# A change to a kernel

A Trainium2 kernel in raw Bass. Each change is traced through the code before it is run; then its result is given, and at the end why.

## The inputs

From the reference program:

~~~python
D_MODEL = 1024
BATCH = 1
SEQ = 256
DEPTH = 1
MIX_WIDTH = D_MODEL
MLA_WIDTH = MIX_WIDTH // 2
RET_WIDTH = MIX_WIDTH - MLA_WIDTH
MLA_HEADS = 4
MLA_NOPE_DIM = 128
MLA_ROPE_DIM = 64
MLA_QK_DIM = MLA_NOPE_DIM + MLA_ROPE_DIM
MLA_V_DIM = MLA_WIDTH // MLA_HEADS
MLA_Q_RANK = 256
MLA_KV_RANK = 128
Q_BLOCK = 128
RET_HEADS = 4
RET_HEAD_DIM = RET_WIDTH // RET_HEADS
RET_CHUNK = 128
MEM_TOKENS = 256
CROSS_HEADS = 4
CROSS_HEAD_DIM = D_MODEL // CROSS_HEADS
N_GROUPS = 4
EXPERTS_PER_GROUP = 8
N_EXPERTS = N_GROUPS * EXPERTS_PER_GROUP
TOP_K = 2
EXPERT_FF = 256
ROPE_BASE = 10000.0
EPS = 1e-6
NEG_INF = -1e30
IN_SPLITS = (MLA_Q_RANK, MLA_KV_RANK, MLA_ROPE_DIM, RET_WIDTH, RET_WIDTH, RET_WIDTH, RET_WIDTH)
IN_COLS = sum(IN_SPLITS)
DEPTH_2 = 2
HEAD_DIM = 64
FOX_HEADS = 8
FOX_WIDTH = FOX_HEADS * HEAD_DIM
POOL_GROUPS = 4
POOL_WINDOWS = (2, 4, 8, 16)
POOL_WIDTH = D_MODEL - FOX_WIDTH
POOL_GROUP_DIM = POOL_WIDTH // POOL_GROUPS
RWKV_HEADS = D_MODEL // HEAD_DIM
def setup_inputs(seed=0):
    out = dict(first_inputs(seed))
    for name, value in second_inputs(seed + 1).items():
        if name != "x":
            out[name + "_2"] = value
    return out
def setup_inputs(seed=0):
    import zlib
    import numpy as np
    out = dict(_drawn_inputs(seed))
    spreads = {}
    factors = {'mla_q_norm_g': 7.082,
     'mla_kv_norm_g': 8.0,
     'mla_q_qk_g': 8.0,
     'mla_k_qk_g': 8.0,
     'ret_gn_g': 13.815,
     'cross_norm_g': 8.0,
     'mem_norm_g': 4.01,
     'cross_q_qk_g': 4.271,
     'cross_k_qk_g': 4.673,
     'hy_f_bias_2': 21.808,
     'hy_q_gain_2': 118.944,
     'hy_k_gain_2': 123.4,
     'rw_k_k_2': 200.0,
     'rw_ln_b_2': 200.0,
     'moe_norm_g': 8.0,
     'router_b_group': 8.0,
     'router_b_expert': 8.0,
     'ffn_norm_2': 3.246,
     'hy_pool_scale_2': 33.063,
     'rw_w0_2': 3.654,
     'rw_w1_2': 8.0,
     'rw_w2_2': 8.0,
     'rw_a0_2': 2.776,
     'rw_a1_2': 3.354,
     'rw_a2_2': 3.321,
     'rw_k_a_2': 20.662,
     'rw_r_k_2': 2.979,
     'rw_ln_w_2': 44.842}
    for name, (base, spread) in spreads.items():
        noise = np.random.default_rng([zlib.crc32(name.encode()), seed]).standard_normal(out[name].shape)
        drawn = base * np.exp(spread * noise) if base else spread * noise
        out[name] = __import__('jax').numpy.asarray(drawn.astype(out[name].dtype))
    for name, factor in factors.items():
        out[name] = (out[name] * factor).astype(out[name].dtype)
    return out
~~~

## The kernel

This version passes the check below. Parts that the changes do not touch are left out, as marked.

~~~python
import itertools
from contextlib import ExitStack
import numpy as np
import concourse.bass as bass
from concourse import mybir
F32 = mybir.dt.float32
R32 = mybir.dt.float32r
I32 = mybir.dt.int32
ALU = mybir.AluOpType
ACT = mybir.ActivationFunctionType
AX = mybir.AxisListType
P = 128
S = 256
T = S // P
D = 1024
KD = D // P
EPS = 1e-6
NEG = -1e30
QR, KVR, RD, RW = 256, 128, 64, 512
H, ND, VD = 4, 128, 128
QK = ND + RD
IN1 = QR + KVR + RD + 4 * RW
G, EPG, FF = 4, 8, 256
FH, HD, FW = 8, 64, 512
# ... lines 25 to 47 left out
    half = 64
# ... lines 49 to 91 left out
    out, at = [], 0
# ... lines 93 to 107 left out
def build(nc, out, phases="ABCDEFGO", **A):
    ctx = ExitStack()
    with ctx:
# ... lines 111 to 123 left out
        def sem(name):
            if name not in sems:
                sems[name] = ctx.enter_context(nc.semaphore(name))
            return sems[name]
# ... lines 128 to 136 left out
        full = {r: sem(f"full_{r}") for r in RINGS}
        moved = {r: sem(f"moved_{r}") for r in RINGS}
# ... lines 139 to 141 left out
        def fill(pe, ring, name):
            n, size = filled[ring], len(RINGS[ring])
            filled[ring] += 1
            jobs[name] = (ring, n)
            if n >= size:
                pe.wait_ge(moved[ring], n - size + 1)
            return RINGS[ring][n % size]
        def take(eng, ring, name):
            n = taken[ring]
            assert jobs[name] == (ring, n), (name, jobs[name], ring, n)
            taken[ring] += 1
            eng.wait_ge(full[ring], n + 1)
            return RINGS[ring][n % len(RINGS[ring])]
        def peek(eng, name):
            ring, n = jobs[name]
            eng.wait_ge(full[ring], n + 1)
            return RINGS[ring][n % len(RINGS[ring])]
        def await_moved(eng, *names):
            need = {}
            for name in names:
                ring, n = jobs[name]
                need[ring] = max(need.get(ring, 0), n + 1)
            for ring, n in need.items():
                eng.wait_ge(moved[ring], n)
# ... lines 166 to 169 left out
        SLOT, SLOTS, MORE = 2048, 8, 5
# ... lines 171 to 179 left out
        def slot_view(slots, parts, kt, cols, as_rounded=False):
# ... lines 181 to 195 left out
        fence = {}
        def unit(name, src, kt, cols, parts=P, slot=None, pieces=None):
# ... lines 198 to 205 left out
        def weights(pe, name, last_job=None):
            n = unit_at[name]
            _, _, slots, value = units[n]
            pe.wait_ge(arrived[slots[0]], value)
            if last_job is not None:
                released[n] = last_job
            return unit_view(name)
        def stream(sp, names):
            for name in names:
# ... lines 215 to 224 left out
                if slots[0] >= SLOTS or name.startswith("f1"):
                    for job in fence.get(name.split(".")[0], ()):
                        ring, k = jobs[job if job in jobs else "cols"]
                        sp.wait_ge(full[ring], k + 1)
                for src, dst in pieces:
                    sp.dma_start(unit_view(name) if dst is None else dst, src).then_inc(arrived[slots[0]], 16)
        def linear_units(name, w, n_cols, k=D):
            kt = k // P
            for c in range(0, n_cols, 512):
                w_ = min(512, n_cols - c)
                step = max(1, min(kt, SLOT // w_))
# ... lines 236 to 256 stand in the diff
                n[0] += 1
# ... lines 258 to 260 left out
        X = sb("X", [P, T, D])
# ... lines 262 to 265 left out
        stat = sb("stat", [P, 256])
# ... lines 267 to 269 left out
        EXTRA = 12288
        work = sb_both("work", WORK)
# ... lines 272 to 274 left out
        ident = C("ident")
        def col(name, n, i=0):
            return cols[:, COL[name] + i:COL[name] + i + n]
        def view(at, *shape, as_rounded=False):
            n = int(np.prod(shape))
            assert at + n <= WORK, (at, n)
            v = rounded("work", at, n) if as_rounded else work[:, at:at + n]
            if len(shape) == 2:
                v = v.rearrange("p (a b) -> p a b", a=shape[0])
            elif len(shape) == 3:
                v = v.rearrange("p (a b c) -> p a b c", a=shape[0], b=shape[1])
            elif len(shape) == 4:
                v = v.rearrange("p (a b c d) -> p a b c d", a=shape[0], b=shape[1], c=shape[2])
            return v
        def view_r(at, *shape):
            return view(at, *shape, as_rounded=True)
        def bc(ap, n, axis):
            v = ap.unsqueeze(axis)
            shape = list(v.shape)
            shape[axis] = n
            return v.to_broadcast(shape)
        hT = view(0, KD, S)
        mixT = view(2048, KD, S)
        xn = view(4096, T, D)
        sq = xn
# ... lines 300 to 305 stand in the diff
                    ready(t)
                nc.scalar.activation(sq[:, t], src[:, t], ACT.Square,
                                     accum_out=stat[:, dst_stat + t:dst_stat + t + 1]).then_inc(sem(f"ss_{u}"), 1)
                act.wait_ge(sem(f"rstd_{u}"), t + 1)
                to, x_ = xn[:, t], src[:, t]
# ... lines 311 to 314 left out
        def rsqrt(pool, dst, src, n, mul, eps, done):
            links["pool"](nc.gpsimd.tensor_scalar(dst, src, mul, eps, ALU.mult, ALU.add))
            nc.gpsimd.tensor_tensor(dst, dst, neghalf[:, 0:n], ALU.pow).then_inc(done, 1)
# ... lines 318 to 322 left out
        def norm_pe(pe, u, xn=xn, tiles=range(T), ring="D"):
            for t in tiles:
                pe.wait_ge(sem(f"xn_{u}"), t + 1)
                for half in range(2):
                    ps = fill(pe, ring, f"hT_{u}.{t}.{half}")
                    for k in range(4):
                        kk = half * 4 + k
                        mm = nc.tensor.transpose(ps[:, k * P:(k + 1) * P], xn[:, t, kk * P:(kk + 1) * P], ident)
                    mm.then_inc(full[ring], 1)
        def norm_dve(dve, u, gain, hT=hT, gi=0, tiles=range(T), gains=None):
            for t in tiles:
                for half in range(2):
                    ps = take(dve, "D", f"hT_{u}.{t}.{half}")
                    nc.vector.tensor_tensor(hT[:, half * 4:half * 4 + 4, t * P:(t + 1) * P],
                                            ps[:, :].rearrange("p (k n) -> p k n", k=4),
                                            bc(col(gain, 4, gi + half * 4) if gains is None else gains[:, half * 4:half * 4 + 4],
# ... lines 339 to 351 stand in the diff
                                           rowsmall[:, 416:420], rowsmall[:, 420:428])
        gain_c = cols[:, P + 2:P + 2 + KD]
        def row_dma(eng, name, r):
            src = A[name]
# ... lines 356 to 390 left out
            nc.tensor.transpose(ps[:, 0:NROWS], rows_in[0:NROWS, :], ident[0:NROWS, 0:NROWS]).then_inc(full["D"], 1)
        def start_dve(dve):
            ps = take(dve, "D", "cols")
            nc.vector.tensor_copy(cols[:, 0:NROWS], ps[:, 0:NROWS]).then_inc(moved["D"], 1)
# ... lines 395 to 421 left out
        def rope(eng, ve, link, x, n, half, t, scratch, step, done=None):
# ... lines 423 to 448 left out
        O = dict(cq=0, ckv=QR, kpe=QR + KVR, rq=448, rk=960, rv=1472, rg=1984)
# ... lines 450 to 452 left out
        memkv = view(22400, T, 2 * D)
# ... lines 454 to 461 left out
        def mixA_pe(pe):
# ... lines 463 to 560 left out
            for t in range(T):
                pe.wait_ge(sem("ro_gated"), t + 1)
                ps = fill(pe, "D", f"roT.{t}")
# ... lines 564 to 571 stand in the diff
                           ps[:, 0:dst.shape[1] * dst.shape[2]].rearrange("p (a b) -> p a b", a=dst.shape[1])
                           ).then_inc(moved["A"], 1)
        def copy_chunk_dve(dve, name, dst):
            ps = take(dve, "D", name)
            nc.vector.tensor_copy(dst, ps[:, 0:dst.shape[1]] if len(dst.shape) == 2 else
                                  ps[:, 0:dst.shape[1] * dst.shape[2]].rearrange("p (a b) -> p a b", a=dst.shape[1])
                                  ).then_inc(moved["D"], 1)
        def mixA_act(act):
# ... lines 580 to 596 left out
            for c, w_ in ((0, 512), (1, 256)):
                ps = take(act, "A", f"uq.{c}.0")
                nc.scalar.copy(qk[:, 0, 0].rearrange("p h d -> p (h d)")[:, c * 512:c * 512 + w_], ps[:, 0:w_]).then_inc(moved["A"], 1)
            for c in range(2):
# ... lines 601 to 603 left out
                nc.scalar.copy(val[:, 0, 2 * c:2 * c + 2], v[:, :, ND:]).then_inc(moved["A"], 1)
            def kv_act(chunks):
                for c in chunks if "B" in phases else ():
# ... lines 607 to 612 stand in the diff
                    nc.scalar.copy(dst[0:n, j, 0:2], ps[0:n, :].rearrange("p (a b) -> p a b", a=2)).then_inc(moved["A"], 1)
            act.wait_ge(sem("nmax"), 1)
            for h in range(H):
                for t, (lo, hi) in enumerate(((0, P), (P, 3 * P))):
                    nc.scalar.activation(sc[:, h, lo:hi], sc[:, h, lo:hi], ACT.Exp, bias=stat[:, 40 + 4 * t + h:41 + 4 * t + h],
                                         accum_out=stat[:, 48 + 4 * t + h:49 + 4 * t + h]).then_inc(sem("exp"), 1)
# ... lines 619 to 628 left out
        def mixA_pool(pool):
# ... lines 630 to 633 left out
            links["pool"](nc.gpsimd.tensor_scalar(stat[:, 20:22], stat[:, 16:18], 1.0 / QR, EPS, ALU.mult, ALU.add))
            links["pool"](nc.gpsimd.tensor_scalar(stat[:, 22:24], stat[:, 18:20], 1.0 / KVR, EPS, ALU.mult, ALU.add))
# ... lines 636 to 641 stand in the diff
            L = links["dve"]
            norm_dve(dve, "a", "attn_norm_g")
            rotary_dve(dve)
            for c in range(5):
                w_ = min(512, IN1 - c * 512)
# ... lines 647 to 663 left out
                nc.vector.tensor_copy(qk[:, 1, 0].rearrange("p h d -> p (h d)")[:, c * 512:c * 512 + w_], ps[:, 0:w_]).then_inc(moved["D"], 1)
# ... lines 665 to 668 left out
                nc.vector.tensor_copy(val[:, 1, 2 * c:2 * c + 2], v[:, :, ND:]).then_inc(moved["D"], 1)
# ... lines 670 to 698 left out
            for j in range(2):
                for kind, dst, n in (("nopeT", nopeT, P), ("ropeT", ropeT, RD)):
                    ps = take(dve, "D", f"{kind}.{j}.1")
                    nc.vector.tensor_copy(dst[0:n, j, 2:4], ps[0:n, :].rearrange("p (a b) -> p a b", a=2)).then_inc(moved["D"], 1)
            await_moved(dve, "ropeT.1.0", "ropeT.1.1")
            for h in range(H):
                ps = take(dve, "D", f"score.{h}")
                nc.vector.tensor_tensor(sc[:, h], ps[:, 0:3 * P], C("cmask"), ALU.add).then_inc(moved["D"], 1)
            await_moved(dve, "score.3")
# ... lines 708 to 713 stand in the diff
                nc.vector.tensor_tensor(sc[:, :, lo:hi], sc[:, :, lo:hi], bc(stat[:, 56 + 4 * t:60 + 4 * t], hi - lo, 2),
# ... lines 715 to 721 left out
                nc.vector.tensor_copy(ro[:, t].rearrange("p h d -> p (h d)"), ps[:, :]).then_inc(moved["D"], 1)
# ... lines 723 to 742 left out
            for t in range(T):
# ... lines 744 to 753 stand in the diff
        def residual_jobs(name, tiles=range(T)):
# ... lines 755 to 759 left out
        DH = D // H
        cq = view(6912, T, D)
        ckT = view(8960, KD, S)
        cqT = view(11008, KD, S)
        csc = view(13056, H, T, S)
        cprT = view(15104, H, T, S)
# ... lines 766 to 814 stand in the diff
                o = (half * 4 + k) * P
# ... lines 816 to 851 stand in the diff
                        i = nc.vector.tensor_tensor(dst[:, half * 4 + j:half * 4 + 4:2, t * P:(t + 1) * P],
                                                    ps[:, :].rearrange("p (k n) -> p k n", k=4)[:, j::2],
                                                    bc(bc(col(gain, 1, j)[:, 0], 2, 1), P, 2), ALU.mult)
# ... lines 855 to 880 stand in the diff
# ... lines 881 to 919 left out
        NE, EPQ, CAP = G * EPG, 4, 32
        NQ = NE // EPQ
# ... lines 922 to 962 left out
        flags = rtv(384, 1, rt=rt2).bitcast(I32)
        if "C" in phases:
            eg, eu, ed = A["expert_w_gate"][0], A["expert_w_up"][0], A["expert_w_down"][0]
            fence["moe"] = ("coT.3",)
            turn = itertools.cycle((0, 1, 2, 3, 8, 9, 10, 11, 12, 4, 5, 6, 7))
            rows8 = lambda w, half: w.rearrange("(p k) n -> p k n", k=KD)[:, 4 * half:4 * half + 4, :]
            def gu_half_unit(q, half, j):
                s, e, name = next(turn), EPQ * q + j, f"moe.gu.{q}.{half}.{j}"
# ... lines 971 to 1009 left out
# ... lines 1010 to 1016 stand in the diff
                    mm = nc.tensor.matmul(ps[:, 0:36], hT[:, k, t * P:(t + 1) * P], wr[:, k, :], start=k == 0, stop=k == KD - 1)
# ... lines 1018 to 1120 left out
        def moe_act(act):
# ... lines 1122 to 1130 left out
                    stepT_act(act, "moe", q - 1, sem("down_moe"))
# ... lines 1132 to 1134 left out
            if "O" in phases:
# ... lines 1136 to 1138 left out
                        stepT_act(act, "ovf", i, sem("down_ovf"), "o")
# ... lines 1140 to 1155 stand in the diff
            tie = C("gidx")
# ... lines 1157 to 1191 left out
            V.tensor_copy(count, ps[:, T * NE:(T + 1) * NE]).then_inc(moved["D"], 1)
# ... lines 1193 to 1277 left out
        hTh, hTl = view_r(6144, KD, S), view_r(0, KD, S)
# ... lines 1279 to 1282 left out
        HIGH_AT = (20480, 22528, 10240, 2048, 4096)
        PIECES = 2
        def split(high, low, value, done):
            links["dve"](nc.vector.tensor_copy(high, value))
            return nc.vector.tensor_tensor(low, value, high.bitcast(F32), ALU.subtract).then_inc(done, 1)
# ... lines 1288 to 1291 left out
        def add_swiglu(ph, u, layer, after, fenced, gu_slots=GU_SLOTS):
# ... lines 1293 to 1308 left out
            def cut(dve, piece_no):
                j, piece = piece_no // PIECES, piece_no % PIECES
                if j >= 3 * n:
                    return
                c, kind = j // 3, j % 3
                if piece == 0:
                    _, _, slots, value = units[unit_at[f"{u}.{'d' if kind == 2 else 'gu'}.{c}"]]
                    dve.wait_ge(arrived[slots[0]], value)
                    before = j - len(HIGH_AT)
                    if before >= 0:
                        cb = before // 3
                        if before % 3 == 2:
                            dve.wait_ge(sem(f"down_{u}"), T * cb + T)
                        else:
                            peek(dve, f"{u}.gu.{T * cb + T - 1}")
                h = high_slot(j)
                k = h.shape[1] // PIECES
                s_ = slice(piece * k, (piece + 1) * k)
                split(h[:, s_], low_slot(j)[:, s_], low_slot(j, False)[:, s_], sem(f"cut_{u}"))
            def gu3_pe(pe, i, middle):
                c, t = i // T, i % T
                released[unit_at[f"{u}.gu.{c}"]] = f"{u}.gu.{T * c + T - 1}"
                ps = fill(pe, "GU", f"{u}.gu.{i}")
# ... lines 1332 to 1337 stand in the diff
                                      k == 0, k == KD - 1)
# ... lines 1339 to 1347 left out
            def down3_pe(pe, i, banks):
# ... lines 1349 to 1353 left out
                for half in range(2):
                    o = slice(half * 512, (half + 1) * 512)
                    for k in range(2):
                        mm = three_passes(banks[2 * t + half][:, :], (s_actTh[:, i % 2, k], s_actTl[:, i % 2, k]),
                                          (high_slot(j)[:, k, o], low_slot(j)[:, k, o]),
# ... lines 1359 to 1372 stand in the diff
                        tr3_pe(pe, i - 1)
# ... lines 1374 to 1377 left out
            def f_act(act):
                norm_act(act, u, X, ready=after(act))
# ... lines 1380 to 1401 stand in the diff
                    if i >= 2:
# ... lines 1403 to 1414 left out
                for t in range(T):
                    dve.wait_ge(sem(f"down_{u}"), T * n - 1 + t)
                    for c in range(2):
# ... lines 1418 to 1423 stand in the diff
                        cut(dve, p_)
# ... lines 1425 to 1443 left out
        def fox_pe(pe):
# ... lines 1445 to 1508 left out
            for t in range(T):
                pe.wait_ge(sem("fgated"), t + 1)
                ps = fill(pe, "A", f"foT.{t}")
# ... lines 1512 to 1519 stand in the diff
                if "O" in phases:
# ... lines 1521 to 1558 left out
        def fox_dve(dve):
# ... lines 1560 to 1585 left out
            V.tensor_scalar(ncumT[0:FH], ps[0:FH, P:3 * P], -1.0, None, ALU.mult).then_inc(moved["D"], 1)
# ... lines 1587 to 1599 left out
                        V.tensor_scalar(fqz[HD:, 1::2, s_], v[HD:], cols[HD:, P:P + 1], None, ALU.mult).then_inc(moved["D"], 1)
                    else:
                        V.tensor_scalar(fkT[:, :, s_], v, cols[:, P + 1:P + 2], None, ALU.mult).then_inc(moved["D"], 1)
# ... lines 1603 to 1617 left out
            for t in range(T):
# ... lines 1619 to 1621 left out
                                ALU.mult).then_inc(moved["D"], 1)
# ... lines 1623 to 1629 stand in the diff
        dxT = view(2048, KD, S)
# ... lines 1631 to 1646 left out
        kk, tmpk = view(3072, D), g_[:, 1]
# ... lines 1648 to 1683 left out
        def rwkv_pe(pe):
# ... lines 1685 to 1752 left out
# ... lines 1753 to 1770 stand in the diff
# ... lines 1771 to 1975 left out
        def rwkv_dve(dve):
# ... lines 1977 to 2000 left out
            V.tensor_copy(fraw.rearrange("p q t c -> p (q t c)"), ps[:, 0:64]).then_inc(moved["D"], 1)
# ... lines 2002 to 2049 left out
            scan_dve(dve, 3)
# ... lines 2051 to 2068 stand in the diff
            for half in range(2):
# ... lines 2070 to 2090 left out
                    V.tensor_tensor(Xi[:, h8], Xi[:, h8], eight(ps), ALU.add).then_inc(moved["D"], 1)
                ps = take(dve, "D", f"dY{lv}.{t}.{half}")
                V.tensor_tensor(Yi[t][:, h8], Yi[t][:, h8], eight(ps), ALU.add).then_inc(moved["D"], 1)
# ... lines 2094 to 2101 left out
                    V.tensor_copy(WZ[:, c, q4, HD:], v[:, :, HD:]).then_inc(moved["D"], 1)
# ... lines 2103 to 2118 left out
                V.tensor_tensor(y, y, ps[w, :].rearrange("p (q d) -> p q d", q=NP_), ALU.add).then_inc(moved["D"], 1)
# ... lines 2120 to 2150 left out
        def group_norm_dve(dve, t):
            group_norm(links["dve"], nc.vector, t, lambda: dve.wait_ge(sem("y_rstd"), t + 1))
            dve.wait_ge(sem("y_done"), t + 1)
# ... lines 2154 to 2229 left out
~~~

## The check

Each version is built for the chip and then run in the instruction-level simulator with its race detector on. The run must end, and the outputs must be finite and agree with the reference within bounds. A version can fail by a data race, a semaphore race, a deadlock, NaN or inf, wrong values, a read of memory that it has not written, or a refusal by the build. The simulator fills memory that was never written with NaN and refuses most reads of bytes that still belong to an earlier tile.

## Change 1, to the kernel above

~~~diff
--- before.py
+++ after.py
@@ -236,21 +236,38 @@
                 for k0 in range(0, kt, step):
                     unit(f"{name}.{c // 512}.{k0}",
                          w[k0 * P:(k0 + step) * P, c:c + w_].rearrange("(k p) n -> p k n", p=P), step, w_)
-        def linear(pe, name, lhsT, n_cols, rings, k=D, second=None, first_col=0):
+        def linear(pe, name, lhsT, n_cols, rings, k=D, second=None, between=None, first_col=0):
             kt = k // P
-            for c in range(first_col, n_cols, 512):
+            starts = list(range(first_col, n_cols, 512))
+            early = 2 if second is not None else 0
+            order = [(c, 0) for c in starts[:early]] + [(c, 1) for c in starts[:early]]
+            order += [(c, t) for c in starts[early:] for t in range(T)]
+            for c, t in order:
+                if t and c == starts[0] and second is not None:
+                    second()
+                if t and c == starts[1 % len(starts)] and between is not None:
+                    between()
                 w_ = min(512, n_cols - c)
                 step = max(1, min(kt, SLOT // w_))
                 last = f"{name}.{c // 512}.{T - 1}"
                 wv = [weights(pe, f"{name}.{c // 512}.{k0}", last) for k0 in range(0, kt, step)]
-                for t in range(T):
-                    if t and c == 0 and second is not None:
-                        second()
-                    ps = fill(pe, rings[t], f"{name}.{c // 512}.{t}")
-                    for kk in range(kt):
-                        mm = nc.tensor.matmul(ps[:, 0:w_], lhsT[:, kk, t * P:(t + 1) * P],
-                                              wv[kk // step][:, kk % step, :], start=kk == 0, stop=kk == kt - 1)
-                    mm.then_inc(full[rings[t]], 1)
+                ps = fill(pe, rings[t], f"{name}.{c // 512}.{t}")
+                for kk in range(kt):
+                    mm = nc.tensor.matmul(ps[:, 0:w_], lhsT[:, kk, t * P:(t + 1) * P],
+                                          wv[kk // step][:, kk % step, :], start=kk == 0, stop=kk == kt - 1)
+                mm.then_inc(full[rings[t]], 1)
+        def out_linear(pe, name, lhsT, ready, middle):
+            for t in range(T):
+                ready(t)
+                for c in range(2):
+                    if t and c:
+                        middle()
+                    wv = [weights(pe, f"{name}.{c}.{k0}", f"{name}.{c}.{T - 1}") for k0 in (0, 4)]
+                    ps = fill(pe, "D", f"{name}.{c}.{t}")
+                    for k in range(KD):
+                        mm = nc.tensor.matmul(ps[:, :], lhsT[:, k, t * P:(t + 1) * P], wv[k // 4][:, k % 4, :],
+                                              start=k == 0, stop=k == KD - 1)
+                    mm.then_inc(full["D"], 1)
         def chain(eng, name):
             s, n = sem(name), [0]
             def link(ins):
@@ -300,6 +317,7 @@
         pe_fns, dve_fns, act_fns, pool_fns, sp_fns = [], [], [], [], []
         links = {}
         early_cuts = {}
+        first_input = {}
         def norm_act(act, u, src, xn=xn, sq=sq, dst_stat=0, ready=None, by_row=False):
             for t in range(T):
                 if ready is not None:
@@ -339,13 +357,14 @@
                                                P, 2), ALU.mult).then_inc(moved["D"], 1)
         def hT_jobs(u, tiles=range(T)):
             return [f"hT_{u}.{t}.{h}" for t in tiles for h in range(2)]
-        def norm_linear(pe, u, name, n_cols, rings):
+        def norm_linear(pe, u, name, n_cols, rings, first=True, between=None):
             def second():
                 norm_pe(pe, u, tiles=(1,))
                 await_moved(pe, *hT_jobs(u, (1,)))
-            norm_pe(pe, u, tiles=(0,))
+            if first:
+                norm_pe(pe, u, tiles=(0,))
             await_moved(pe, *hT_jobs(u, (0,)))
-            linear(pe, name, hT, n_cols, rings, second=second)
+            linear(pe, name, hT, n_cols, rings, second=second, between=between)
         rows_in = view(18100, P)
         n_const1 = CONST["invf"][1]
         q_g, k_g, bias_e, bias_g, fbias = (rowsmall[:, 0:QK], rowsmall[:, QK:2 * QK], rowsmall[:, 384:416],
@@ -564,8 +583,12 @@
                 for h in range(H):
                     mm = nc.tensor.transpose(ps[:, h * P:(h + 1) * P], ro[:, t, h], ident)
                 mm.then_inc(full["D"], 1)
-            await_moved(pe, "roT.1", "oT.1")
-            linear(pe, "w_out", mixT, D, "DD")
+            pe.wait_ge(sem("ck_scaled"), 1)
+            for t in range(T):
+                for half in range(2):
+                    transposed(pe, "D", f"ckT.{t}.{half}", memkv, t, half)
+            await_moved(pe, "oT.1")
+            out_linear(pe, "w_out", mixT, lambda t: await_moved(pe, f"roT.{t}"), lambda: norm_pe(pe, "b", tiles=(0,)))
         def copy_chunk_act(act, name, dst):
             ps = take(act, "A", name)
             nc.scalar.copy(dst, ps[:, 0:dst.shape[1]] if len(dst.shape) == 2 else
@@ -607,6 +630,7 @@
                     for t in range(T):
                         copy_chunk_act(act, f"w_kv.{c}.{t}", memkv[:, t, c * 512:(c + 1) * 512])
             kv_act((0, 1))
+            heads_act(act, "ck", memkv[:, :, 0:D], H, 192, range(T), view(16000, 1, D))
             for j in range(2):
                 for kind, dst, n in (("nopeT", nopeT, P), ("ropeT", ropeT, RD)):
                     ps = take(act, "A", f"{kind}.{j}.0")
@@ -636,6 +660,8 @@
             nc.gpsimd.tensor_tensor(stat[:, 20:24], stat[:, 20:24], neghalf[:, 0:4], ALU.pow).then_inc(sem("rstd_lat"), 1)
             pool.wait_ge(sem("ss_qk"), 1)
             rsqrt(pool, stat[:, 80:96], stat[:, 64:80], 16, 1.0 / QK, EPS, sem("rstd_qk"))
+            pool.wait_ge(sem("ss_ck"), 8)
+            rsqrt(pool, stat[:, 200:208], stat[:, 192:200], 8, 1.0 / DH, EPS, sem("rstd_ck"))
             pool.wait_ge(sem("ro_var"), 1)
             rsqrt(pool, stat[:, 112:120], stat[:, 96:104], 8, 1.0, EPS, sem("ro_rstd"))
         def mixA_dve(dve):
@@ -708,6 +734,8 @@
             L(nc.vector.tensor_reduce(stat[:, 40:44], sc[:, :, 0:P], AX.X, ALU.max, negate=True))
             nc.vector.tensor_reduce(stat[:, 44:48], sc[:, :, P:], AX.X, ALU.max, negate=True).then_inc(sem("nmax"), 1)
             rope_retention(1)
+            dve.wait_ge(sem("rstd_ck"), 1)
+            scale_heads(memkv[:, :, 0:D], H, 200, range(T), sem("ck_scaled"))
             dve.wait_ge(sem("exp"), 8)
             L(nc.vector.reciprocal(stat[:, 56:64], stat[:, 48:56]))
             for t, (lo, hi) in enumerate(((0, P), (P, 3 * P))):
@@ -744,10 +772,13 @@
                 ps = take(dve, "D", f"roT.{t}")
                 nc.vector.tensor_tensor(mixT[:, 4:8, t * P:(t + 1) * P], ps[:, :].rearrange("p (k n) -> p k n", k=4),
                                         bc(col("ret_gn_g", 4), P, 2), ALU.mult).then_inc(moved["D"], 1)
-            residual_dve(dve, "w_out")
-        def residual_dve(dve, name):
-            for c in range(2):
-                for t in range(T):
+            headsT_dve(dve, "ckT", ckT, "cross_k_qk_g", range(T))
+            residual_dve(dve, "w_out", lambda: norm_dve(dve, "b", "cross_norm_g", tiles=(0,)))
+        def residual_dve(dve, name, middle):
+            for t in range(T):
+                for c in range(2):
+                    if t and c:
+                        middle()
                     ps = take(dve, "D", f"{name}.{c}.{t}")
                     nc.vector.tensor_tensor(X[:, t, c * 512:(c + 1) * 512], X[:, t, c * 512:(c + 1) * 512], ps[:, :],
                                             ALU.add).then_inc(moved["D"], 1)
@@ -766,49 +797,54 @@
         if "B" in phases:
             linear_units("w_cq", dram2("cross_w_q"), D)
             linear_units("w_co", dram2("cross_w_o"), D)
-        def heads_act(act, u, src, n, at, sq=sq):
+        def heads_act(act, u, src, n, at, tiles, sq=sq):
             w_ = src.shape[2] // n
-            for t in range(T):
+            for t in tiles:
                 if t and sq.shape[1] == 1:
                     act.wait_ge(sem(f"ss_{u}"), n * t)
                 for h in range(n):
                     nc.scalar.activation(sq[:, t % sq.shape[1], h * w_:(h + 1) * w_], src[:, t, h * w_:(h + 1) * w_], ACT.Square,
                                          accum_out=stat[:, at + n * t + h:at + n * t + h + 1]).then_inc(sem(f"ss_{u}"), 1)
         def cross_pe(pe):
-            norm_T = lambda name, src: [transposed(pe, "D", f"{name}.{t}.{half}", src, t, half)
-                                        for t in range(T) for half in range(2)]
-            pe.wait_ge(sem("ck_scaled"), 1)
-            norm_T("ckT", memkv)
-            norm_linear(pe, "b", "w_cq", D, "AD")
-            pe.wait_ge(sem("cq_scaled"), 1)
-            norm_T("cqT", cq)
-            await_moved(pe, "cqT.1.1")
-            for h in range(H):
-                ps = fill(pe, "D", f"cscore.{h}")
-                for t in range(T):
-                    for k in range(2):
-                        mm = nc.tensor.matmul(ps[:, t * S:(t + 1) * S], cqT[:, 2 * h + k, t * P:(t + 1) * P],
-                                              ckT[:, 2 * h + k, :], start=k == 0, stop=k == 1)
-                mm.then_inc(full["D"], 1)
-            for h in range(H):
-                pe.wait_ge(sem("cprob"), h + 1)
-                ps = fill(pe, "A", f"cprT.{h}")
-                for m in range(T):
-                    for t in range(T):
-                        mm = nc.tensor.transpose(ps[:, m * S + t * P:m * S + (t + 1) * P],
-                                                 csc[:, h, t, m * P:(m + 1) * P], ident)
-                mm.then_inc(full["A"], 1)
-            for h in range(H):
-                await_moved(pe, f"cprT.{h}")
-                ps = fill(pe, "A", f"coT.{h}")
-                for d in range(2):
-                    for m in range(T):
-                        o = D + h * DH + d * P
-                        mm = nc.tensor.matmul(ps[:, d * S:(d + 1) * S], memkv[:, m, o:o + P], cprT[:, h, m],
-                                              start=m == 0, stop=m == 1)
-                mm.then_inc(full["A"], 1)
-            await_moved(pe, "coT.3")
-            linear(pe, "w_co", mixT, D, "DD")
+            def queries(t):
+                pe.wait_ge(sem("cq_scaled"), t + 1)
+                for half in range(2):
+                    transposed(pe, "D", f"cqT.{t}.{half}", cq, t, half)
+            def scores(t):
+                await_moved(pe, f"cqT.{t}.1")
+                for hp in range(2):
+                    ps = fill(pe, "A", f"cscore.{t}.{hp}")
+                    for h in (2 * hp, 2 * hp + 1):
+                        for k in range(2):
+                            mm = nc.tensor.matmul(ps[:, (h % 2) * S:(h % 2 + 1) * S], cqT[:, 2 * h + k, t * P:(t + 1) * P],
+                                                  ckT[:, 2 * h + k, :], start=k == 0, stop=k == 1)
+                    mm.then_inc(full["A"], 1)
+            def outputs(t):
+                for hp in range(2):
+                    pe.wait_ge(sem("cprob"), 2 * t + hp + 1)
+                    ps = fill(pe, "A", f"cprT.{t}.{hp}")
+                    for i in range(2):
+                        for m in range(T):
+                            mm = nc.tensor.transpose(ps[:, (2 * i + m) * P:(2 * i + m + 1) * P],
+                                                     csc[:, 2 * hp + i, t, m * P:(m + 1) * P], ident)
+                    mm.then_inc(full["A"], 1)
+                for hp in range(2):
+                    await_moved(pe, f"cprT.{t}.{hp}")
+                    ps = fill(pe, "A", f"coT.{t}.{hp}")
+                    for i in range(2):
+                        for d in range(2):
+                            h = 2 * hp + i
+                            for m in range(T):
+                                o = D + h * DH + d * P
+                                mm = nc.tensor.matmul(ps[:, (2 * i + d) * P:(2 * i + d + 1) * P], memkv[:, m, o:o + P],
+                                                      cprT[:, h, m, t * P:(t + 1) * P], start=m == 0, stop=m == 1)
+                    mm.then_inc(full["A"], 1)
+                await_moved(pe, f"coT.{t}.1")
+            norm_linear(pe, "b", "w_cq", D, "AD", first=False, between=lambda: queries(0))
+            scores(0)
+            queries(1)
+            scores(1)
+            out_linear(pe, "w_co", mixT, outputs, lambda: norm_pe(pe, "c", tiles=(0,)))
         def transposed(pe, ring, name, src, t, half):
             ps = fill(pe, ring, name)
             for k in range(4):
@@ -816,36 +852,42 @@
                 mm = nc.tensor.transpose(ps[:, k * P:(k + 1) * P], src[:, t, o:o + P], ident)
             mm.then_inc(full[ring], 1)
         def cross_act(act):
-            await_moved(act, "w_kv.3.1")
-            heads_act(act, "ck", memkv[:, :, 0:D], H, 192, view(16000, 1, D))
             norm_act(act, "b", X, ready=after_residual(act, "w_out"))
             for c in range(2):
                 copy_chunk_act(act, f"w_cq.{c}.0", cq[:, 0, c * 512:(c + 1) * 512])
-            await_moved(act, "w_cq.1.0", "w_cq.1.1")
-            heads_act(act, "cq", cq, H, 208)
-            for h in range(H):
-                act.wait_ge(sem("cnmax"), h + 1)
-                for t in range(T):
-                    nc.scalar.activation(csc[:, h, t], csc[:, h, t], ACT.Exp,
-                                         bias=stat[:, 224 + 2 * h + t:225 + 2 * h + t],
-                                         accum_out=stat[:, 232 + 2 * h + t:233 + 2 * h + t]).then_inc(sem("cexp"), 1)
-            for h in range(H):
-                copy_chunk_act(act, f"cprT.{h}", cprT[:, h])
-            for h in range(H):
-                copy_chunk_act(act, f"coT.{h}", mixT[:, 2 * h:2 * h + 2])
+            for t in range(T):
+                await_moved(act, f"w_cq.1.{t}")
+                heads_act(act, "cq", cq, H, 208, (t,))
+            for t in range(T):
+                for hp in range(2):
+                    ps = take(act, "A", f"cscore.{t}.{hp}")
+                    act.wait_ge(sem("cnmax"), 2 * t + hp + 1)
+                    for i in range(2):
+                        n = 4 * t + 2 * hp + i
+                        e = nc.scalar.activation(csc[:, 2 * hp + i, t], ps[:, i * S:(i + 1) * S], ACT.Exp,
+                                                 bias=stat[:, 224 + n:225 + n], accum_out=stat[:, 232 + n:233 + n])
+                    e.then_inc(moved["A"], 1)
+            for t in range(T):
+                for hp in range(2):
+                    ps = take(act, "A", f"cprT.{t}.{hp}")
+                    nc.scalar.copy(cprT[:, 2 * hp:2 * hp + 2, :, t * P:(t + 1) * P],
+                                   ps[:, :].rearrange("p (i m n) -> p i m n", i=2, m=2)).then_inc(moved["A"], 1)
+                for hp in range(2):
+                    ps = take(act, "A", f"coT.{t}.{hp}")
+                    nc.scalar.copy(mixT[:, 4 * hp:4 * hp + 4, t * P:(t + 1) * P],
+                                   ps[:, :].rearrange("p (k n) -> p k n", k=4)).then_inc(moved["A"], 1)
         def cross_pool(pool):
-            pool.wait_ge(sem("ss_ck"), 8)
-            rsqrt(pool, stat[:, 200:208], stat[:, 192:200], 8, 1.0 / DH, EPS, sem("rstd_ck"))
             norm_pool(pool, "b")
-            pool.wait_ge(sem("ss_cq"), 8)
-            rsqrt(pool, stat[:, 216:224], stat[:, 208:216], 8, 1.0, 256 * EPS, sem("rstd_cq"))
-        def scale_heads(dve, x, n, at, done):
-            for t in range(T):
+            for t in range(T):
+                pool.wait_ge(sem("ss_cq"), 4 * t + 4)
+                rsqrt(pool, stat[:, 216 + 4 * t:220 + 4 * t], stat[:, 208 + 4 * t:212 + 4 * t], 4, 1.0, 256 * EPS, sem("rstd_cq"))
+        def scale_heads(x, n, at, tiles, done):
+            for t in tiles:
                 v = x[:, t].rearrange("p (h d) -> p h d", h=n)
                 last = nc.vector.tensor_tensor(v, v, bc(stat[:, at + n * t:at + n * (t + 1)], v.shape[2], 2), ALU.mult)
             last.then_inc(done, 1)
-        def headsT_dve(dve, name, dst, gain):
-            for t in range(T):
+        def headsT_dve(dve, name, dst, gain, tiles):
+            for t in tiles:
                 for half in range(2):
                     ps = take(dve, "D", f"{name}.{t}.{half}")
                     for j in range(2):
@@ -855,26 +897,33 @@
                     i.then_inc(moved["D"], 1)
         def cross_dve(dve):
             L = links["dve"]
-            dve.wait_ge(sem("rstd_ck"), 1)
-            scale_heads(dve, memkv[:, :, 0:D], H, 200, sem("ck_scaled"))
-            headsT_dve(dve, "ckT", ckT, "cross_k_qk_g")
-            norm_dve(dve, "b", "cross_norm_g")
-            for c in range(2):
-                copy_chunk_dve(dve, f"w_cq.{c}.1", cq[:, 1, c * 512:(c + 1) * 512])
+            def scores_max(t):
+                for hp in range(2):
+                    ps = peek(dve, f"cscore.{t}.{hp}")
+                    nc.vector.tensor_reduce(stat[:, 224 + 4 * t + 2 * hp:226 + 4 * t + 2 * hp],
+                                            ps[:, :].rearrange("p (h n) -> p h n", h=2), AX.X, ALU.max,
+                                            negate=True).then_inc(sem("cnmax"), 1)
+            norm_dve(dve, "b", "cross_norm_g", tiles=(1,))
             dve.wait_ge(sem("rstd_cq"), 1)
-            scale_heads(dve, cq, H, 216, sem("cq_scaled"))
-            headsT_dve(dve, "cqT", cqT, "cross_q_qk_g")
-            for h in range(H):
-                copy_chunk_dve(dve, f"cscore.{h}", csc[:, h])
-                await_moved(dve, f"cscore.{h}")
-                nc.vector.tensor_reduce(stat[:, 224 + 2 * h:226 + 2 * h], csc[:, h], AX.X, ALU.max,
-                                        negate=True).then_inc(sem("cnmax"), 1)
-            for h in range(H):
-                dve.wait_ge(sem("cexp"), 2 * h + 2)
-                r = stat[:, 240 + 2 * h:242 + 2 * h]
-                L(nc.vector.reciprocal(r, stat[:, 232 + 2 * h:234 + 2 * h]))
-                nc.vector.tensor_tensor(csc[:, h], csc[:, h], bc(r, S, 2), ALU.mult).then_inc(sem("cprob"), 1)
-            residual_dve(dve, "w_co")
+            scale_heads(cq, H, 216, (0,), sem("cq_scaled"))
+            copy_chunk_dve(dve, "w_cq.0.1", cq[:, 1, 0:512])
+            headsT_dve(dve, "cqT", cqT, "cross_q_qk_g", (0,))
+            copy_chunk_dve(dve, "w_cq.1.1", cq[:, 1, 512:1024])
+            scores_max(0)
+            dve.wait_ge(sem("rstd_cq"), 2)
+            scale_heads(cq, H, 216, (1,), sem("cq_scaled"))
+            headsT_dve(dve, "cqT", cqT, "cross_q_qk_g", (1,))
+            scores_max(1)
+            for t in range(T):
+                for hp in range(2):
+                    await_moved(dve, f"cscore.{t}.{hp}")
+                    n = 4 * t + 2 * hp
+                    r = stat[:, 240 + n:242 + n]
+                    L(nc.vector.reciprocal(r, stat[:, 232 + n:234 + n]))
+                    h2 = slice(2 * hp, 2 * hp + 2)
+                    nc.vector.tensor_tensor(csc[:, h2, t], csc[:, h2, t], bc(r, S, 2), ALU.mult).then_inc(sem("cprob"), 1)
+            dve.wait_ge(sem("gain_c_in"), 16)
+            residual_dve(dve, "w_co", lambda: norm_dve(dve, "c", None, tiles=(0,), gains=gain_c))
         pe_fns.append(("B", cross_pe)); act_fns.append(("B", cross_act))
         pool_fns.append(("B", cross_pool)); dve_fns.append(("B", cross_dve))
         sil = view(10240, 2, FF)
@@ -1010,7 +1059,8 @@
         def moe_pe(pe):
             pe.wait_ge(sem("wr_in"), 32)
             for t in range(T):
-                norm_pe(pe, "c", tiles=(t,))
+                if t:
+                    norm_pe(pe, "c", tiles=(t,))
                 await_moved(pe, *hT_jobs("c", (t,)))
                 ps = fill(pe, "D", f"logit.{t}")
                 for k in range(KD):
@@ -1140,16 +1190,16 @@
                 overflow(act, body)
         def moe_pool(pool):
             if "B" in phases:
-                peek(pool, "coT.3")
+                peek(pool, "coT.1.1")
             pool.dma_start(wr[:, :, 0:G], A["router_w_group"][0].rearrange("(p k) n -> p k n", k=KD)).then_inc(sem("wr_in"), 16)
             pool.dma_start(wr[:, :, G:], A["router_w_expert"][0].rearrange("(p k) n -> p k n", k=KD)).then_inc(sem("wr_in"), 16)
             norm_pool(pool, "c")
         def moe_dve(dve):
             L = links["dve"]
             V = nc.vector
-            dve.wait_ge(sem("gain_c_in"), 16)
-            for t in range(T):
-                norm_dve(dve, "c", None, tiles=(t,), gains=gain_c)
+            for t in range(T):
+                if t:
+                    norm_dve(dve, "c", None, tiles=(t,), gains=gain_c)
                 ps = take(dve, "D", f"logit.{t}")
                 V.tensor_copy(logit[:, t], ps[:, 0:36]).then_inc(moved["D"], 1)
             await_moved(dve, "logit.1")
@@ -1332,6 +1382,8 @@
                 tok = slice(t * P, (t + 1) * P)
                 for k in range(KD):
                     j, kk = 3 * c + k // 4, k % 4
+                    if i < T and kk == 0:
+                        pe.wait_ge(sem(f"input_cut_{u}"), 2 * i + k // 4 + 1)
                     if kk % 2 == 0 and t == 0:
                         pe.wait_ge(sem(f"cut_{u}"), cut_ready(j, kk // 2))
                     mm = three_passes(ps[:, :], (hTh[:, k, tok], hTl[:, k, tok]), (high_slot(j)[:, kk], low_slot(j)[:, kk]),
@@ -1359,14 +1411,11 @@
                                           c == 0 and k == 0, c == n - 1 and k == 1)
                 mm.then_inc(sem(f"down_{u}"), 1)
             def f_pe(pe):
-                norm_pe(pe, u, tiles=(0,))
                 drained(pe, "D", "A")
                 banks = fill(pe, "Y4", f"y_{u}")
                 for i in range(T * n + 1):
                     if i == 1:
                         norm_pe(pe, u, tiles=(1,), ring="N")
-                    if i < T:
-                        pe.wait_ge(sem(f"input_cut_{u}"), i + 1)
                     if i < T * n:
                         gu3_pe(pe, i, (lambda: tr3_pe(pe, i - 1)) if i else None)
                     else:
@@ -1380,22 +1429,11 @@
                 for i in range(T * n):
                     step_act(act, u, i, sil=s_sil)
             def f_dve(dve):
-                if {"E": "D", "G": "F"}[ph] not in phases:
-                    first_cuts(dve)
                 piece = 2 * PIECES
-                for t in range(T):
-                    for half in range(2):
-                        ps = take(dve, "DN"[t], f"hT_{u}.{t}.{half}")
-                        h4, tok = slice(half * 4, half * 4 + 4), slice(t * P, (t + 1) * P)
-                        nc.vector.tensor_tensor(hT[:, h4, tok], ps[:, :].rearrange("p (k n) -> p k n", k=4),
-                                                bc(col("ffn_norm_2", 4, KD * layer + half * 4), P, 2),
-                                                ALU.mult).then_inc(moved["DN"[t]], 1)
-                    await_moved(dve, f"hT_{u}.{t}.1")
-                    split(hTh[:, :, tok], hTl[:, :, tok], hT[:, :, tok], sem(f"input_cut_{u}"))
-                    if t == 0:
-                        for _ in range(PIECES):
-                            cut(dve, piece)
-                            piece += 1
+                for _ in range(PIECES):
+                    cut(dve, piece)
+                    piece += 1
+                input_dve(dve, 1)
                 for i in range(T * n):
                     ps = take(dve, "GU", f"{u}.gu.{i}")
                     dve.wait_ge(sem(f"silu_{u}"), i + 1)
@@ -1418,6 +1456,17 @@
                         last = nc.vector.tensor_tensor(X[:, t, c * 512:(c + 1) * 512], X[:, t, c * 512:(c + 1) * 512],
                                                        BANK[4 + 2 * t + c][:, :], ALU.add)
                     last.then_inc(moved["Y4"] if t else sem(f"added_{u}"), 1)
+            def input_dve(dve, t):
+                for half in range(2):
+                    ring = "DN"[t]
+                    ps = take(dve, ring, f"hT_{u}.{t}.{half}")
+                    h4, tok = slice(half * 4, half * 4 + 4), slice(t * P, (t + 1) * P)
+                    nc.vector.tensor_tensor(hT[:, h4, tok], ps[:, :].rearrange("p (k n) -> p k n", k=4),
+                                            bc(col("ffn_norm_2", 4, KD * layer + half * 4), P, 2),
+                                            ALU.mult).then_inc(moved[ring], 1)
+                    await_moved(dve, f"hT_{u}.{t}.{half}")
+                    split(hTh[:, h4, tok], hTl[:, h4, tok], hT[:, h4, tok], sem(f"input_cut_{u}"))
+            first_input[ph] = lambda dve: input_dve(dve, 0)
             def first_cuts(dve):
                 if ph in phases:
                     for p_ in range(2 * PIECES):
@@ -1512,8 +1561,8 @@
                 for k in range(4):
                     mm = nc.tensor.transpose(ps[:, k * P:(k + 1) * P], fo[:, t, k * P:(k + 1) * P], ident)
                 mm.then_inc(full["A"], 1)
-            await_moved(pe, "foT.1", "fmixed.1")
-            linear(pe, "w_out2", mixT, D, "DD")
+            await_moved(pe, "fmixed.1")
+            out_linear(pe, "w_out2", mixT, lambda t: await_moved(pe, f"foT.{t}"), lambda: norm_pe(pe, "f0", tiles=(0,)))
         def fox_act(act):
             if "C" in phases:
                 await_moved(act, f"x.{NQ - 1}.1.1")
@@ -1623,7 +1672,7 @@
                 await_moved(dve, f"fo.{t}")
                 V.tensor_tensor(fo[:, t], fo[:, t], fproj[:, t, OG:OG + FW], ALU.mult).then_inc(sem("fgated"), 1)
             early_cuts["E"](dve)
-            residual_dve(dve, "w_out2")
+            residual_dve(dve, "w_out2", lambda: first_input["E"](dve))
         pe_fns.append(("D", fox_pe)); act_fns.append(("D", fox_act))
         pool_fns.append(("D", fox_pool)); dve_fns.append(("D", fox_dve))
         add_swiglu("E", "f0", 0, lambda act: after_residual(act, "w_out2"), ("fmixed.1", "fo.1"))
@@ -1753,18 +1802,12 @@
             chunks_pe(pe, 1)
             scan_pe(pe, 2)
             scan_pe(pe, 3)
-            for t in range(T):
+            def outputs(t):
                 pe.wait_ge(sem("y_done"), t + 1)
                 for half in range(2):
                     transposed(pe, "D", f"ryT.{t}.{half}", r_, t, half)
                 await_moved(pe, f"ryT.{t}.1")
-                for c in range(2):
-                    wv = [weights(pe, f"w_ro.{c}.{k0}", f"w_ro.{c}.1") for k0 in (0, 4)]
-                    ps = fill(pe, "D", f"w_ro.{c}.{t}")
-                    for k in range(KD):
-                        mm = nc.tensor.matmul(ps[:, :], mixT[:, k, t * P:(t + 1) * P], wv[k // 4][:, k % 4, :],
-                                              start=k == 0, stop=k == KD - 1)
-                    mm.then_inc(full["D"], 1)
+            out_linear(pe, "w_ro", mixT, outputs, lambda: norm_pe(pe, "f1", tiles=(0,)))
         def turn_pe(pe, t):
             pe.wait_ge(sem("hats"), t + 1)
             for g in range(4):
@@ -2051,18 +2094,23 @@
             moments_dve(dve, 1, range(RH))
             variance_dve(dve, 1)
             for t in range(T):
-                if t:
-                    group_norm_dve(dve, t)
                 for half in range(2):
                     ps = take(dve, "D", f"ryT.{t}.{half}")
                     V.tensor_copy(mixT[:, half * 4:half * 4 + 4, t * P:(t + 1) * P],
                                   ps[:, :].rearrange("p (k n) -> p k n", k=4)).then_inc(moved["D"], 1)
-                if t:
-                    early_cuts["G"](dve)
-                for c in range(2):
-                    ps = take(dve, "D", f"w_ro.{c}.{t}")
-                    x_ = X[:, t, c * 512:(c + 1) * 512]
-                    V.tensor_tensor(x_, x_, ps[:, :], ALU.add).then_inc(moved["D"], 1)
+                if t == 0:
+                    group_norm_dve(dve, 1)
+                    for c in range(2):
+                        ps = take(dve, "D", f"w_ro.{c}.0")
+                        x_ = X[:, 0, c * 512:(c + 1) * 512]
+                        V.tensor_tensor(x_, x_, ps[:, :], ALU.add).then_inc(moved["D"], 1)
+            early_cuts["G"](dve)
+            for c in range(2):
+                if c:
+                    first_input["G"](dve)
+                ps = take(dve, "D", f"w_ro.{c}.1")
+                x_ = X[:, 1, c * 512:(c + 1) * 512]
+                V.tensor_tensor(x_, x_, ps[:, :], ALU.add).then_inc(moved["D"], 1)
         eight = lambda ps: ps[:, :].rearrange("p (h n) -> p h n", h=8)
         def products_dve(dve, t):
             V = nc.vector
~~~

### Trace

1. The diff, hunk by hunk.
 - `linear`: tile 0 of the first two column chunks now comes before tile 1 when `second` is given, and a `between` callback is added. New `out_linear` has rows outer, columns inner, on ring D.
 - `norm_linear`: gains `first` and `between`.
 - `mixA_pe`/`mixA_act`/`mixA_pool`/`mixA_dve`: the `ck` norm and `ckT` (work 8960 to 11008) move here from phase B. It touches `ss_ck`, `rstd_ck`, `ck_scaled`, stat 192 to 208 and scratch at 16000.
 - `residual_dve`: row-outer order with a `middle` callback.
 - `cross_*`: jobs are renamed by tile and head pair (`cscore.t.hp`, `cprT.t.hp`, `coT.t.hp`). Scores move to ring A, and exp reads PSUM directly. `cq_scaled` and `rstd_cq` now count tiles.
 - `moe_*`: norm c tile 0 moves into `w_co`. Pool peeks `coT.1.1`.
 - SwiGLU: `input_cut` is counted per half. The first input moves into the preceding residual.
 - fox and rwkv: output projections go through `out_linear`.

2. Ring order in the first query projection. With starts 0 and 512, `order` is (0,0), (512,0), (0,1), (512,1). On ring D the PE fills hT_b.1.0, hT_b.1.1, w_cq.0.1, cqT.0.0, cqT.0.1, w_cq.1.1, cqT.1.0, cqT.1.1. DVE takes norm b tile 1, `"w_cq.0.1"`, cqT tile 0, `"w_cq.1.1"`, cqT tile 1. The two sequences match, so the assert in `take` holds.
 Ring A is w_cq.0.0, w_cq.1.0, cscore.0.0, .0.1, .1.0, .1.1, then for each tile cprT twice and coT twice. ACT takes them in that order.

3. Could the query chain form a cycle? `queries(0)` waits for `cq_scaled` 1, which needs `rstd_cq` 1, then `ss_cq` 4, then ACT's squares of `cq[:,0]`. Those wait only for moved w_cq.1.0, filled before `second()`. ACT must first finish norm b for both tiles, which depends on the w_out residuals, already queued. No cycle appears.

4. Output projection of phase A. The PE's D order is w_out.0.0, w_out.1.0, w_out.0.1, hT_b.0.0, hT_b.0.1, w_out.1.1. `residual_dve` takes the same order, with `middle` at t=1, c=1. `ckT` takes precede it on both sides. This closes for rings. The w_co order is analogous, with hT_c.0 in the middle. `gain_c_in` is waited for before that.

5. Score banks. DVE peeks `cscore.t.hp` and reduces it, incrementing `cnmax`. ACT does `act.wait_ge(sem("cnmax"), 2 * t + hp + 1)`, then two exps, with `e.then_inc(moved["A"], 1)` on the last. DVE and ACT never read one bank together, and the PE refills only after `moved`. DVE normalises `csc` after `await_moved`. Stat columns 224+n and 232+n with n=4t+2hp+i are consistent with the reduce at 224+4t+2hp. This closes.

6. ACT's `ck` squares. After `kv_act((0, 1))`, ACT has issued copies w_kv.0.0, .0.1, .1.0, .1.1 into `memkv[:, t, c*512:...]`. The next line is `heads_act(act, "ck", memkv[:, :, 0:D], ...)`.
 Its t=0, h=2 square reads `memkv[:, 0, 512:768]`, written two instructions earlier by the copy of w_kv.1.0. Is there a wait on that copy? The removed block had `await_moved(act, "w_kv.3.1")` in front, and nothing replaces it. `copy_chunk_act` waits only for `full["A"]`.
 Through `fill`, taking w_kv.1.1 (job n) implies only `moved >= n - size + 1`. That covers w_kv.1.0 (job n-1) only if ring A had one bank; its size is left out.
 The Trainium skill (VectorE's DRAIN section) reports a same-engine read-after-write seen stale without a semaphore, a ScalarE accumulator case among them. This code also waits on itself elsewhere: `await_moved(act, f"w_cq.1.{t}")` and `act.wait_ge(sem(f"ss_{u}"), n * t)`. With two or more banks, this is an unordered write and read of `memkv`.

7. Names: who still uses the retired jobs? `coT.3`, `cscore.h` and `cprT.h` no longer exist. The pool's peek became `coT.1.1`. The line `fence["moe"] = ("coT.3",)` is not in the diff. In `stream`, the fence does `ring, k = jobs[job if job in jobs else "cols"]`. Since `coT.3` is not in `jobs`, no KeyError arises and the fence silently becomes a wait for `cols`, the parameter transpose done at the start.

8. What that fence protected. `turn` starts 0, 1, 2, 3, 8, 9, 10, 11, 12. Slots from 8 up (MORE = 5) lie in `work` from EXTRA = 12288, each SLOT = 2048 wide. Slot 8 is 12288 to 14336, slot 9 to 16384, slot 10 to 18432, slot 11 to 20480, slot 12 to 22528.
 Phase B has `csc` at 13056 to 15104, `cprT` at 15104 to 17152, and `memkv` from 22400. All are live until the coT matmuls. `cqT` at 11008 to 13056 also overlaps slot 8. With the wait reduced to `cols`, the SP DMA into slots 8 to 10 is not ordered against ACT's exp writes to `csc`, DVE's scaling, or the PE's reads of `csc` and `cprT`.

9. Does another wait order it? The SP queue is in order, so slots 0 to 3 must be released first. If those held w_co, release at `w_co.c.1` would cover coT. Slot assignment is in left-out lines. `turn` places 4 to 7 last, which fits w_co sitting there and w_cq in 0 to 3; w_cq's last job, w_cq.1.1, precedes every cscore. Under that placement the MoE weights enter `csc`'s range while it is being written. The explicit fence in the earlier version also points to a need.

10. Remaining places.
 - SwiGLU: `input_cut` reaches 2 per tile. The PE waits for 2i + k//4 + 1 at k=0 and k=4, giving 1, 2 for i=0 and 3, 4 for i=1. This agrees with `input_dve`'s halves.
 - f_pe: hT_f0.0 is filled in the middle of w_out2 and taken by `first_input["E"]` at the same place.
 - rwkv: the PE's D order is ryT.0, w_ro.0.0, w_ro.1.0, ryT.1, w_ro.0.1, hT_f1.0, w_ro.1.1. DVE matches this, with `group_norm_dve(dve, 1)` before its tile 0 residual. `y_done` 2 comes from work independent of it.
 - Placement of `ckT` and scratch 16000 against phase A's buffers rests on left-out lines.

11. Weighing. No ring mismatch or cycle was found. Two orderings are lost: the MoE fence that falls back to `cols`, letting expert weight DMAs run into `csc`/`cprT`, and the missing wait between ACT's `memkv` copies and its squares. The `memkv` one is met first in program order. Either should be reported by the race detector before values are compared, so a data race is expected.

Verdict before the run: it fails with a data race (chance of passing: 4 in 100).

### Result

The version failed with a data race.

~~~text
RaceCondition: Single-core race (core 0)
READ(work) without proper synchronization with prior op WRITE(work) which is Activation instruction #31, but this READ is only synchronized with Activation instructions through #30.
Prior Instruction I-8210 : ACT TensorCopy wait:S[full_A]>=10 out=[dt.float32@work_set+22400:[[26496, 128], [1, 512]]] in=[dt.float32@bank5_set:[[512, 128], [1, 512]]]  update:S[moved_A]++1
Current Instruction I-8217 : ACT Activation out=[dt.float32@work_set+16000:[[26496, 128], [1, 256]], dt.float32@stat_set+192:[[256, 128], [1, 1]]] in=[dt.float32@work_set+22400:[[26496, 128], [1, 256]], 0, 1, 0] func=ActivationFunctionType.Square  update:S[ss_ck]++1
~~~

## Trying a fix

Step 6: I-8210, Activation instruction #31, is the copy of w_kv.0.0 into `work` at 22400; I-8217, the first `ss_ck` square, is synchronized only through #30. A wait for `moved` of w_kv.1.1 covers all four copies. Steps 7 to 9: the stale "coT.3" fence becomes "coT.1.1".

~~~diff
--- before.py
+++ after.py
@@ -631,4 +631,5 @@
                         copy_chunk_act(act, f"w_kv.{c}.{t}", memkv[:, t, c * 512:(c + 1) * 512])
             kv_act((0, 1))
+            await_moved(act, "w_kv.1.1")
             heads_act(act, "ck", memkv[:, :, 0:D], H, 192, range(T), view(16000, 1, D))
             for j in range(2):
@@ -1013,5 +1014,5 @@
         if "C" in phases:
             eg, eu, ed = A["expert_w_gate"][0], A["expert_w_up"][0], A["expert_w_down"][0]
-            fence["moe"] = ("coT.3",)
+            fence["moe"] = ("coT.1.1",)
             turn = itertools.cycle((0, 1, 2, 3, 8, 9, 10, 11, 12, 4, 5, 6, 7))
             rows8 = lambda w, half: w.rearrange("(p k) n -> p k n", k=KD)[:, 4 * half:4 * half + 4, :]
~~~

The new wait counts copies that ACT has already issued, so it adds no cycle. The fence now holds expert weights back until the last matmuls reading `cprT` and `memkv` are complete, and those need only w_co, likely streamed earlier. What remains open is whether `ckT` at 8960, the scratch at 16000 or stat 192 to 208 meets a live phase A buffer, or whether the SwiGLU reordering hides a race. Passing is more likely than not. Chance of passing: 77 in 100.

The patched version passed the check.

The run confirms that the patched version passes with both lines together; neither was tested alone, and it was not run on a chip. The reported fault is cured: the new wait puts the squares after the copies that they read. What the fence line protects rests on slot addresses in left-out lines. The forecast's "need only w_co" is false: the coT.1.1 matmuls also need `cprT.1.1` moved, hence `cprob`. Its guess about streaming rested on left-out lines.

## Why change 1 failed

The rule is the message's: issue order alone is not synchronization between two compute instructions on ACT. Before the change, `await_moved(act, "w_kv.3.1")` in `cross_act` protected the squares, and the change deleted it.

Chip harm is unclear. The Trainium skill reports stale same-engine reads between consecutive operations and says that one intervening DVE op removed them. Here three ACT copies stand between the named pair, so the run does not show that a chip would read stale bytes there.

The trace in hindsight. Step 6 decided it, with w_kv.1.0 and h=2 as its pair; the message names the first copy and the first square.

Step 6 is false in "written two instructions earlier": the w_kv.1.1 copy and the h=0 and h=1 squares lie between, so the copy is four compute instructions earlier. The result settles the doubt about ring A's size: its refill waits did not cover w_kv.0.0.

Steps 7 to 9 named a second fault, the stale fence. The patched version mends it; its own failure was not run. The slot addresses in step 8 and the w_co placement in step 9 rested on left-out lines.

To carry over. When a block is moved, check that some completion wait still orders it after every write that it reads, including writes by its own engine. Where those writes count up one semaphore in order, a wait for the last of them is enough. When job names change, search for strings looked up with a silent fallback, such as the fence's `cols`.
